# A change to a kernel

A Trainium2 kernel in Tile. Each change is traced through the code before it is run; then its result is given, and at the end why.

## The inputs

From the reference program:

~~~python
D_MODEL = 2048
BATCH = 1
SEQ = 256
DEPTH = 2
N_MIXERS = 2
EPS = 1e-6
CONV_WIDTH = 4
SSD_EXPAND = 2
SSD_D_INNER = SSD_EXPAND * D_MODEL
SSD_HEAD_DIM = 64
SSD_HEADS = SSD_D_INNER // SSD_HEAD_DIM
SSD_GROUPS = 8
SSD_HEADS_PER_GROUP = SSD_HEADS // SSD_GROUPS
SSD_D_STATE = 128
SSD_CHUNK = 128
SSD_BC_WIDTH = SSD_GROUPS * SSD_D_STATE
SSD_CONV_DIM = SSD_D_INNER + 2 * SSD_BC_WIDTH
SSD_PROJ = SSD_D_INNER + SSD_CONV_DIM + SSD_HEADS
ML_D_INNER = 2 * D_MODEL
ML_HEADS = 8
ML_V_DIM = ML_D_INNER // ML_HEADS
ML_QK_DIM = ML_V_DIM // 2
ML_QK_WIDTH = 2 * ML_HEADS * ML_QK_DIM
ML_CHUNK = 64
ML_PROJ = ML_QK_WIDTH + 3 * ML_D_INNER + 2 * ML_HEADS
N_SSD = (DEPTH + 1) // 2
N_ML = DEPTH // 2
kernel_name = "hybrid_ssd_mlstm_adaln_trunk"
F32 = jnp.float32
~~~

The reference program's inputs, by name, type and shape:

~~~text
x: float32 [1, 256, 2048]
c: float32 [1, 2048]
norm_w: float32 [2, 2048]
ada_w: float32 [2, 2048, 6144]
ada_b: float32 [2, 6144]
ssd_w_in: float32 [1, 2048, 10304]
ssd_conv_w: float32 [1, 4, 6144]
ssd_conv_b: float32 [1, 6144]
ssd_dt_bias: float32 [1, 64]
ssd_a_log: float32 [1, 64]
ssd_d: float32 [1, 64]
ssd_norm_w: float32 [1, 4096]
ssd_w_out: float32 [1, 4096, 2048]
ml_w_in: float32 [1, 2048, 16400]
ml_conv_w: float32 [1, 4, 4096]
ml_conv_b: float32 [1, 4096]
ml_igate_b: float32 [1, 8]
ml_fgate_b: float32 [1, 8]
ml_norm_w: float32 [1, 4096]
ml_w_out: float32 [1, 4096, 2048]
final_norm_w: float32 [2048]
~~~

## The kernel

This version passes the check below. Parts that the changes do not touch are left out, as marked.

~~~python
from contextlib import ExitStack
import concourse.bass as bass
import concourse.tile as tile
from concourse import mybir
from concourse.masks import make_identity
from concourse._compat import with_exitstack
F32 = mybir.dt.float32
F32R = mybir.dt.float32r
AF = mybir.ActivationFunctionType
ALU = mybir.AluOpType
P = 128
T = 256
D = 2048
KC = D // P
NG = 8
EPS = 1e-6
_VEC = [("c", 16), ("nw0", 16), ("nw1", 16), ("ab0", 48), ("ab1", 48), ("scw", 192), ("scb", 48),
        ("dsk", 32), ("snw", 32), ("mcw", 128), ("mcb", 32), ("mnw", 32), ("fnw", 16),
        ("dtb", 1), ("alog", 1), ("gb", 1)]
VOFF = {}
_o = 0
for _n, _w in _VEC:
# ... lines 23 to 28 stand in the diff
    PS = bass.MemoryType.PSUM
    cp = ctx.enter_context(tc.tile_pool(name="cp", bufs=1))
    wp = ctx.enter_context(tc.tile_pool(name="wp", bufs=4))
    sp = ctx.enter_context(tc.tile_pool(name="sp", bufs=2))
    pj = ctx.enter_context(tc.tile_pool(name="pj", bufs=4, space=PS))
    pm = ctx.enter_context(tc.tile_pool(name="pm", bufs=4, space=PS))
    uid = [0]
    def nm(s):
        uid[0] += 1
        return f"{s}{uid[0]}"
    def misc():
        return pm.tile([P, 512], F32, tag="ms", name=nm("ms"))
    def act(out, in_, func, **kw):
        nc.scalar.activation(out, in_, func, **kw)
    def stt(out, a, s, b, op0, op1):
        nc.vector.scalar_tensor_tensor(out, a, s, b, op0, op1)
    V = cp.tile([P, NV], F32, tag="V", name="V")
    xT = cp.tile([P, KC, T], F32, tag="xT", name="xT")
    hT = cp.tile([P, KC, 2 * T], F32R, tag="hT", name="hT")
    ident = cp.tile([P, P], F32, tag="ident", name="ident")
    ones = cp.tile([P, P], F32, tag="ones", name="ones")
    mask = cp.tile([P, 384], F32, tag="mask", name="mask")
    nhalf = cp.tile([P, 2], F32, tag="nhalf", name="nhalf")
    cond = cp.tile([P, 16], F32, tag="cond", name="cond")
    mod = [cp.tile([P, 48], F32, tag=f"mod{i}", name=f"mod{i}") for i in range(2)]
    amul = [cp.tile([P, 16], F32, tag=f"am{i}", name=f"am{i}") for i in range(2)]
    def vec(n, i=0, w=1):
        o, _ = VOFF[n]
        return V[:, o + i:o + i + w]
# ... lines 58 to 61 left out
    nc.vector.memset(ones, 1.0)
# ... lines 63 to 67 left out
    tc0 = sp.tile([P, 16], F32, tag="tc0", name="tc0", bufs=1)
    act(tc0, vec("c", 0, 16), AF.Tanh, scale=0.5)
    stt(cond, tc0, 1.0, vec("c", 0, 16), ALU.add, ALU.mult)
# ... lines 71 to 88 stand in the diff
            self.g, self.over = g, False
        def step(self):
            if not self.over:
                try:
                    next(self.g)
                except StopIteration:
                    self.over = True
            return not self.over
    def spawn(g):
        b = Bg(g)
        gens.append(b)
        return b
    def run_bg():
        for b in list(gens):
            b.step()
            if b.over:
                gens.remove(b)
    def finish(bs):
        while not all(b.over for b in bs):
            run_bg()
    acc_tiles = {}
    def ada_work(it):
# ... lines 111 to 133 stand in the diff
            raw = wp.tile([P, 1024], F32, tag="raw", name=nm("raw"), bufs=6)
            nc.sync.dma_start(raw, it["src"][:, 1024 * half:1024 * (half + 1)])
            it["raw"].append(raw)
    def split(it, half):
        hi = wp.tile([P, 1024], F32R, tag="hi", name=nm("hi"))
        lo = wp.tile([P, 1024], F32R, tag="lo", name=nm("lo"))
        r = it["raw"][half]
        act(hi, r, AF.Copy)
        nc.vector.tensor_tensor(lo, r, hi.bitcast(F32), ALU.subtract)
        it[half] = (hi, lo)
# ... lines 144 to 151 stand in the diff
        nc_cols = 1024 // u.nk
        k0 = (it["ti"] * 2 + half) * u.nk
        if u.kind == "fm":
            for b in range(u.nblk):
                bank, off = u.banks[b // 2], (b % 2) * T
                for kk in range(u.nk):
# ... lines 158 to 165 stand in the diff
                    nc.tensor.matmul(o, lo[:, w0:w0 + P], ah, start=False, stop=last, skip_group_check=True)
        else:
            for kk in range(u.nk):
                k = k0 + kk
                ah, al = u.actk(k)
                wh, wl = hi[:, kk * 512:(kk + 1) * 512], lo[:, kk * 512:(kk + 1) * 512]
                for tb in range(2):
                    s = slice(tb * P, (tb + 1) * P)
                    o = u.banks[tb]
# ... lines 175 to 181 stand in the diff
        nc.gpsimd.tensor_tensor(r, v, nhalf, ALU.pow)
        return r
# ... lines 184 to 207 stand in the diff
        rb = st.rstd()
        nc.vector.tensor_copy(rb_sb, rb)
    def h_chunk(layer, k):
        tmp = sp.tile([P, T], F32, tag="t1", name=nm("htmp"), bufs=3)
        sh = mod[layer][:, k:k + 1]
        stt(tmp, xT[:, k, :], amul[layer][:, k:k + 1], rb_sb, ALU.mult, ALU.mult)
        act(hT[:, k, 0:T], tmp, AF.Identity, bias=sh)
        stt(hT[:, k, T:2 * T], tmp, sh, hT[:, k, 0:T].bitcast(F32), ALU.add, ALU.subtract)
    def h_act(k):
        return hT[:, k, 0:T], hT[:, k, T:2 * T]
    def softplus(x, out):
        w = sp.tile([P, 3, T], F32, tag="e6", name=nm("spw"))
        e, z, z2 = w[:, 0, :], w[:, 1, :], w[:, 2, :]
        stt(e, x, -1.0, x, ALU.mult, ALU.min)
        act(e, e, AF.Exp)
        nc.vector.tensor_scalar(z, e, 2.0, None, ALU.add)
# ... lines 224 to 230 left out
        stt(out, x, 0.0, e, ALU.max, ALU.add)
    def silu2(bank, dest2):
        t = sp.tile([P, 2, T], F32, tag="th", name=nm("th"))
        act(t, bank, AF.Tanh, scale=0.5)
        stt(dest2, t, 1.0, bank, ALU.add, ALU.mult)
    def pair(bank):
        return bank.rearrange("p (b t) -> p b t", b=2)
    def gen_z(banks, dest):
        for i, bk in enumerate(banks):
            silu2(pair(bk), dest[:, 2 * i:2 * i + 2, :])
# ... lines 241 to 268 stand in the diff
            y = ytiles[groups[k // 4]]
            return y[:, k % 4, 0:T], y[:, k % 4, T:2 * T]
# ... lines 271 to 282 stand in the diff
        tag = (layer, groups[-1])
        for u in range(4):
            def before(u=u):
                if u == 0:
                    finish([held[layer, g] for g in groups])
            d = op_done(layer, u, st, last)
            def done(banks, d=d, u=u):
                d(banks)
                if u == 3:
                    passes.add(tag)
                    if after:
                        after()
# ... lines 295 to 302 stand in the diff
    acs = cp.tile([P, T], F32, tag="rowA", name="acs")
    dsk = cp.tile([P, 32], F32, tag="dskh", name="dskh")
    nc.vector.tensor_scalar(dsk, vec("dsk", 0, 32), 0.5, None, ALU.mult)
    cbm = {}
    xs_t, sz_t, z_done, x_done, cb_done = {}, {}, {}, {}, {}
# ... lines 308 to 315 stand in the diff
            na = sp.tile([P, 1], F32, tag="na", name="na", bufs=1)
            act(na, vec("alog"), AF.Exp)
            nc.vector.tensor_scalar(na, na, -1.0, None, ALU.mult)
            nc.vector.tensor_scalar(tmp, dt, na, None, ALU.mult)
            for c in range(2):
                s = slice(c * P, (c + 1) * P)
                nc.vector.tensor_tensor_scan(acs[:, s], ones, tmp[:, s], 0.0, ALU.mult, ALU.add)
            cr = tmp[:, 0:P]
            nc.vector.tensor_scalar(cr, acs[:, 0:P], -1.0, acs[:, P - 1:P], ALU.mult, ALU.add)
            yield
            p1, p2 = misc(), misc()
            for c in range(2):
                nc.tensor.transpose(p1[:, c * P:(c + 1) * P], dt[:, c * P:(c + 1) * P], ident)
                nc.tensor.transpose(p2[:, c * P:(c + 1) * P], acs[:, c * P:(c + 1) * P], ident)
            nc.tensor.transpose(p2[:, 2 * P:3 * P], cr, ident)
            nc.vector.tensor_scalar(dtT, p1[:, 0:T].rearrange("p (c h) -> p c h", c=2)[:, :, 0:64],
                                    0.5, None, ALU.mult)
            nc.vector.tensor_copy(acT, p2[:, 0:384].rearrange("p (c h) -> p c h", c=3)[:, :, 0:64])
            yield
# ... lines 335 to 342 stand in the diff
                    nc.tensor.matmul(ps[:, 0:T], bc[:, i, 0:P], bc[:, 2 + i, :], start=True, stop=True)
                    nc.tensor.matmul(ps[:, T:384], bc[:, i, P:T], bc[:, 2 + i, P:T], start=True, stop=True)
                    m = sp.tile([P, 384], F32, tag="cbm", name=nm("cbm"), bufs=3)
                    stt(m, ps[:, 0:384], 0.25, mask, ALU.mult, ALU.mult)
                    cbm[2 * j + i] = m
                    yield
            held["bc", j] = spawn(g())
# ... lines 350 to 367 stand in the diff
            acb[j] = sp.tile([P, 4, T], F32, tag="a4", name=nm("acb"))
            h0 = 8 * g + 4 * j
            for h in range(4):
# ... lines 371 to 373 left out
        def decay(j):
            e = E[j] = sp.tile([P, 4, 384], F32, tag="e6", name=nm("E"))
            for h in range(4):
                hh = 8 * g + 4 * j + h
                a = acb[j][:, h, :]
                act(e[:, h, 0:P], a[:, 0:P], AF.Relu, scale=-1.0, bias=acT[:, 0, hh:hh + 1])
                act(e[:, h, 256:384], a[:, P:T], AF.Relu, scale=-1.0, bias=acT[:, 1, hh:hh + 1])
# ... lines 381 to 387 stand in the diff
        decay(0)
        yield
        yield from gate_ok(lambda: held["bc", g // 2].over and x_done[g].over)
        xs = xs_t[g]
        X = sp.tile([P, 2, 8, 64], F32, tag="s4c", name=nm("X"))
        for tb in range(2):
# ... lines 394 to 463 stand in the diff
        out, e = [], 0
        for i, it in enumerate(w):
            out.append(it)
            while e < len(extra) and (e + 1) * n <= (i + 1) * len(extra):
                out.append(extra[e])
# ... lines 469 to 483 stand in the diff
    G = cp.tile([P, T], F32, tag="rowA", name="G")
    mnw = cp.tile([P, 32], F32, tag="mnwh", name="mnwh")
    nc.vector.tensor_scalar(mnw, vec("mnw", 0, 32), 0.5, None, ALU.mult)
# ... lines 487 to 494 stand in the diff
            act(ip[0:8, :], xx[32:40, :], AF.Copy)
            yield
            nc.vector.tensor_scalar(xx, xx, -1.0, None, ALU.mult)
            softplus(xx, lf)
            yield
            nc.vector.tensor_scalar(lf, lf, -1.0, None, ALU.mult)
            for_scan = sp.tile([P, T], F32, tag="t1", name="onesr", bufs=3)
            nc.vector.memset(for_scan, 1.0)
            bc = xx
            nc.vector.tensor_tensor_scan(bc, for_scan, lf, 0.0, ALU.mult, ALU.add)
            nc.vector.tensor_tensor(ip, ip, bc, ALU.subtract)
            nc.vector.tensor_tensor_scan(G, ip, ip, 0.0, ALU.max, ALU.max)
            nc.vector.tensor_tensor(lf, bc, G, ALU.add)
            yield
            p1, p2 = misc(), misc()
            for c in range(2):
                nc.tensor.transpose(p1[:, c * P:(c + 1) * P], lf[:, c * P:(c + 1) * P], ident)
                nc.tensor.transpose(p2[:, c * P:(c + 1) * P], ip[:, c * P:(c + 1) * P], ident)
            act(eT, p1[:, 0:T].rearrange("p (c h) -> p c h", c=2)[:, :, 0:8], AF.Exp, scale=-1.0)
            nc.vector.tensor_scalar(ncT, p2[:, 0:T].rearrange("p (c h) -> p c h", c=2)[:, :, 0:8],
# ... lines 515 to 521 stand in the diff
        def f(banks):
            qk_t[h] = sp.tile([P, 4, T], F32, tag="a4", name=nm("qk"))
            qk_d[h] = spawn(gen_conv(banks, "mcw", "mcb", [2 * h, 2 * h + 1, 16 + 2 * h, 17 + 2 * h], qk_t[h]))
            held[1, h] = spawn(gen_ml(h))
        return f
    def v_done(h):
        def f(banks):
            v_t[h] = sp.tile([P, 2, 512], F32, tag="s4c", name=nm("v"))
            for tb in range(2):
                act(v_t[h][:, tb, :], banks[tb], AF.Copy)
        return f
    def o_done(h):
        def f(banks):
            to_t[h] = sp.tile([P, 4, T], F32, tag="s4b", name=nm("to"))
            for i in range(2):
                act(to_t[h][:, 2 * i:2 * i + 2, :], pair(banks[i]), AF.Tanh, scale=0.5)
        return f
    def zp_done(h):
        def f(banks):
            zp_t[h] = sp.tile([P, 4, T], F32, tag="s4a", name=nm("zp"))
            zp_d[h] = spawn(gen_z(banks, zp_t[h]))
        return f
    def gen_ml(h):
# ... lines 545 to 549 left out
        EP = sp.tile([P, 2, 384], F32, tag="e6", name=nm("EP"))
        e, pp = EP[:, 0, :], EP[:, 1, :]
# ... lines 552 to 554 left out
        act(e, e, AF.Exp, scale=-1.0)
        stt(e, e, 1.0 / 64, mask, ALU.mult, ALU.mult)
        yield from gate_ok(lambda: qk_d[h].over)
        q, k = qk_t[h][:, 0:2, :], qk_t[h][:, 2:4, :]
        ps = misc()
        for c in range(2):
            nc.tensor.matmul(ps[:, 0:T], k[:, c, 0:P], q[:, c, :], start=(c == 0), stop=(c == 1))
        for c in range(2):
            nc.tensor.matmul(ps[:, T:384], k[:, c, P:T], q[:, c, P:T], start=(c == 0), stop=(c == 1))
        yield
# ... lines 565 to 575 stand in the diff
        yield
        yield from gate_ok(lambda: h in v_t and h in to_t)
        v, to = v_t[h], to_t[h]
        for b in range(4):
            ps = misc()
            nc.tensor.matmul(ps[:, 0:T], v[:, 0, b * P:(b + 1) * P], pp[:, 0:T], start=True, stop=False,
                             skip_group_check=True)
            nc.tensor.matmul(ps[:, P:T], v[:, 1, b * P:(b + 1) * P], pp[:, T:384], start=False, stop=True,
# ... lines 584 to 598 stand in the diff
        yield
        rb = bcast(r)
        yield
        yield from gate_ok(lambda: h in zp_d and zp_d[h].over)
        zp = zp_t[h]
        nc.vector.tensor_tensor(to, to, zp, ALU.mult)
        yield
        if h in (3, 7):
            yield from gate_ok(lambda: (1, h - 1 if h == 3 else 5) in passes)
        ytiles[h] = wp.tile([P, 4, 2 * T], F32R, tag="y", name=nm("y"), bufs=4)
        norm_write(to, rb, lambda i: mnw[:, i:i + 1], 4 * h, ytiles[h])
        yield
    def ml_unit(u, kind, done):
        add_unit(Unit(kind, 4, 2, 4, h_act, done), [wml[u, q] for q in range(4)])
    st2 = RowStat()
    add_unit(Unit("fm", 1, 8, 1, h_act, gates_done), [wgt])
    for h in range(NG):
        ml_unit(4 * h, "fm", qk_done(h))
        ml_unit(4 * h + 1, "tm", v_done(h))
        ml_unit(4 * h + 2, "fm", o_done(h))
        ml_unit(4 * h + 3, "fm", zp_done(h))
        if h == 3:
            add_out_pass(1, (0, 1, 2), st2, False, None, wmo)
    add_out_pass(1, (3, 4, 5), st2, False, None, wmo)
    def final():
        rb = st2.rstd()
        nc.vector.tensor_copy(rb_sb, rb)
        for i in range(4):
            o = sp.tile([P, 4, T], F32, tag=("s4a", "s4b")[i % 2], name=nm("o"))
            for b in range(4):
                k = 4 * i + b
# ... lines 630 to 636 stand in the diff
            halves.append((n, 0))
            halves.append((n, 1))
        else:
            halves.append((n, None))
    LOOK_LOAD, LOOK_SPLIT = 3, 3
    loads = [it for it in items if it["kind"] != "h"]
    for n, it in enumerate(loads):
        it["ln"] = n
    nload = [0]
    def prep(j):
        n, half = halves[j]
        it = items[n]
        if it["kind"] == "h":
            for k in it["ks"]:
                h_chunk(it["layer"], k)
            return
        while nload[0] < min(len(loads), it["ln"] + LOOK_LOAD):
            load(loads[nload[0]])
            nload[0] += 1
        if it["kind"] == "a":
            ada_work(it)
        else:
            split(it, half)
    done_prep = 0
    for j in range(len(halves)):
        n, half = halves[j]
        look = j
        cnt = 0
        while look + 1 < len(halves) and cnt < LOOK_SPLIT:
            look += 1
            if items[halves[look][0]]["kind"] == "w":
                cnt += 1
        while done_prep <= look:
            prep(done_prep)
            done_prep += 1
        if items[n]["kind"] != "w":
            continue
        run_bg()
        mm(items[n], half)
    while gens:
        run_bg()
def _tiles(w, cols, nk):
    import numpy as np
    k, n = w.shape[0], len(cols) * P
    a = np.empty((k, n), w.dtype)
    for i, c in enumerate(cols):
        a[:, i * P:(i + 1) * P] = w[:, c:c + P]
    a = a.reshape(k // (nk * P), nk, P, n)
    return np.ascontiguousarray(a.transpose(0, 2, 1, 3)).reshape(k // (nk * P), P, nk * n)
def _layout(i):
# ... lines 687 to 705 left out
    put("fnw", pk(f(i["final_norm_w"])))
    put("dtb", f(i["ssd_dt_bias"])[0].reshape(64, 1))
    put("alog", f(i["ssd_a_log"])[0].reshape(64, 1))
    o = VOFF["gb"][0]
    vecs[0:8, o] = f(i["ml_fgate_b"])[0]
# ... lines 711 to 717 stand in the diff
    su = [[8192 + 128 * (2 * j + a) for a in range(2)] + [9216 + 128 * (2 * j + a) for a in range(2)]
          for j in range(4)]
    for g in range(8):
        su.append([512 * g + 128 * b for b in range(4)])
        su.append([4096 + 512 * g + 128 * b for b in range(4)])
    wss = np.stack([_tiles(ws, u, 4) for u in su])
# ... lines 724 to 752 left out
~~~

## The check

Each version is built for the chip and then run in the instruction-level simulator with its race detector on. The run must end, and the outputs must be finite and agree with the reference within bounds. A version can fail by a data race, a semaphore race, a deadlock, NaN or inf, wrong values, a read of memory that it has not written, or a refusal by the build. The simulator fills memory that was never written with NaN and refuses most reads of bytes that still belong to an earlier tile. Tile gives a tile its slot at its first write; tiles of one tag take their slots in the order in which the code first writes them, while other ready work may be reordered; a deadlock over slots is found when the kernel is built.

## Change 1, to the kernel above

~~~diff
--- before.py
+++ after.py
@@ -23,6 +23,11 @@
     VOFF[_n] = (_o, _w)
     _o += _w
 NV = _o
+PRE = [("bc", 0), ("x", 0), ("x", 1), ("bc", 1), ("z", 0), ("z", 1), ("x", 2), ("z", 2)]
+POST = [("dt", 0), ("z", 3, (0, 4)), ("x", 3, (0, 8)), ("op", (0, 1, 2), (0, 4)),
+        ("bc", 2), ("z", 4, (1, 2)), ("x", 4, (1, 2)), ("bc", 3, (1, 2)), ("z", 5, (1, 4)), ("x", 5, (1, 4)),
+        ("z", 6, (1, 3)), ("x", 6, (1, 3)), ("z", 7, (1, 3)), ("x", 7, (1, 3)),
+        ("op", (3, 4, 5), (1, 6)), ("op", (6, 7))]
 @with_exitstack
 def trunk_kernel(ctx, tc, xt, vecs, ada, wdt, wss, wso, wgt, wml, wmo, outT):
     nc = tc.nc
@@ -71,18 +76,18 @@
     nc.vector.tensor_scalar(cond, cond, 0.5, None, ALU.mult)
     items = []
     class Unit:
-        def __init__(self, kind, nblk, nk, ntile, actk, done, before=None, bufs_name="pj"):
+        def __init__(self, kind, nblk, nk, ntile, actk, done, before=None, park=None):
             self.kind, self.nblk, self.nk, self.ntile = kind, nblk, nk, ntile
             self.actk, self.done, self.before = actk, done, before
             self.banks = None
-            self.seen = set()
+            self.park = park
             self.ktot = nk * 2 * ntile
     def add_unit(unit, srcs):
         assert len(srcs) == unit.ntile
         for i, s in enumerate(srcs):
             items.append(dict(kind="w", src=s, unit=unit, ti=i))
     def ada_items(layer, cc):
-        return [dict(kind="a", src=ada[layer, cc, q], layer=layer, cc=cc, q=q) for q in range(4)]
+        return [dict(kind="a", src=ada[layer, cc, q], layer=layer, cc=cc, q=q) for q in range(8)]
     gens = []
     class Bg:
         def __init__(self, g):
@@ -111,23 +116,27 @@
         layer, cc, q = it["layer"], it["cc"], it["q"]
         raw = it["raw"]
         if q == 0:
-            acc_tiles[layer, cc] = sp.tile([P, 512], F32, tag="adaacc", name=nm("aacc"), bufs=1)
+            acc_tiles[layer, cc] = sp.tile([P, 1024], F32, tag="adaacc", name=nm("aacc"), bufs=1)
         acc = acc_tiles[layer, cc]
-        for kk in range(4):
-            k = 4 * q + kk
+        for kk in range(2):
+            k = 2 * q + kk
             if k == 0:
-                nc.vector.tensor_scalar(acc, raw[0][:, 0:512], cond[:, 0:1], None, ALU.mult)
+                nc.vector.tensor_scalar(acc, raw[0], cond[:, 0:1], None, ALU.mult)
             else:
-                stt(acc, raw[kk // 2][:, kk % 2 * 512:(kk % 2 + 1) * 512], cond[:, k:k + 1], acc, ALU.mult, ALU.add)
-        if q == 3:
-            ps = misc()
-            for b in range(4):
-                nc.tensor.matmul(ps[:, b:b + 1], acc[:, b * P:(b + 1) * P], ones[:, 0:1], start=True, stop=True)
-            m = mod[layer][:, 4 * cc:4 * cc + 4]
-            nc.vector.tensor_tensor(m, ps[:, 0:4], vec(f"ab{layer}", 4 * cc, 4), ALU.add)
-            if 4 <= cc < 8:
-                j = 4 * cc - 16
-                stt(amul[layer][:, j:j + 4], m, 1.0, vec(f"nw{layer}", j, 4), ALU.add, ALU.mult)
+                stt(acc, raw[kk], cond[:, k:k + 1], acc, ALU.mult, ALU.add)
+        if q == 7:
+            sm = sp.tile([P, 8], F32, tag="asum", name=nm("asum"))
+            for j in range(2):
+                ps = misc()
+                for b in range(4):
+                    sl = slice(b * P, (b + 1) * P)
+                    nc.tensor.transpose(ps[:, sl], acc[:, j * 512 + b * P:j * 512 + (b + 1) * P], ident)
+                    act(ps[:, sl], ps[:, sl], AF.Copy, accum_out=sm[:, 4 * j + b:4 * j + b + 1])
+                o = (4 * cc + 16 * j) if cc < 4 else (32 + 8 * (cc - 4) + 4 * j)
+                m = mod[layer][:, o:o + 4]
+                nc.vector.tensor_tensor(m, sm[:, 4 * j:4 * j + 4], vec(f"ab{layer}", o, 4), ALU.add)
+                if j and cc < 4:
+                    stt(amul[layer][:, 4 * cc:4 * cc + 4], m, 1.0, vec(f"nw{layer}", 4 * cc, 4), ALU.add, ALU.mult)
     def load(it):
         it["raw"] = []
         for half in range(2):
@@ -144,8 +153,9 @@
     def mm(it, half):
         u = it["unit"]
         hi, lo = it.pop(half)
-        if it["ti"] == 0 and half == 0:
-            if u.before:
+        fresh = half == 0 and (it["ti"] == 0 or u.park is not None)
+        if fresh:
+            if u.before and it["ti"] == 0:
                 u.before()
             nb = 2 if u.kind == "tm" else (u.nblk + 1) // 2
             u.banks = [pj.tile([P, 512], F32, tag="pj", name=nm("pj")) for _ in range(nb)]
@@ -158,8 +168,8 @@
                     k = k0 + kk
                     ah, al = u.actk(k)
                     w0 = kk * nc_cols + b * P
-                    first = k == 0 and b % 2 == 0
-                    last = k == u.ktot - 1
+                    first = fresh and kk == 0 and b % 2 == 0
+                    last = kk == u.nk - 1 and half == 1 and (u.park is not None or it["ti"] == u.ntile - 1)
                     o = bank[:, off:off + T]
                     nc.tensor.matmul(o, hi[:, w0:w0 + P], ah, start=first, stop=False, skip_group_check=True)
                     nc.tensor.matmul(o, hi[:, w0:w0 + P], al, start=False, stop=False, skip_group_check=True)
@@ -175,7 +185,17 @@
                     nc.tensor.matmul(o, ah[:, s], wh, start=(k == 0), stop=False)
                     nc.tensor.matmul(o, al[:, s], wh, start=False, stop=False)
                     nc.tensor.matmul(o, ah[:, s], wl, start=False, stop=(k == u.ktot - 1))
-        if it["ti"] == u.ntile - 1 and half == 1:
+        if half == 0:
+            return
+        if u.park is not None:
+            dst = u.park()
+            for i, bk in enumerate(u.banks):
+                if it["ti"] == 0:
+                    act(dst[i], bk, AF.Copy)
+                else:
+                    nc.vector.tensor_tensor(dst[i], dst[i], bk, ALU.add)
+            u.banks = dst
+        if it["ti"] == u.ntile - 1:
             u.done(u.banks)
     def stat_to_bcast(v):
         r = sp.tile([P, 2], F32, tag="rs", name=nm("rs"))
@@ -184,24 +204,26 @@
     def bcast(r):
         dg = sp.tile([P, T], F32, tag="gb", name=nm("dg"))
         for tb in range(2):
-            nc.vector.tensor_scalar(dg[:, tb * P:(tb + 1) * P], ident, r[:, tb:tb + 1], None, ALU.mult)
+            nc.vector.tensor_scalar(dg[:, tb * P:(tb + 1) * P], ones, r[:, tb:tb + 1], None, ALU.mult)
         rb = misc()
-        nc.tensor.matmul(rb[:, 0:T], ones, dg, start=True, stop=True)
+        for tb in range(2):
+            nc.tensor.transpose(rb[:, tb * P:(tb + 1) * P], dg[:, tb * P:(tb + 1) * P], ident)
         return rb[:, 0:T]
+    def token_sq(u, outs):
+        for tb in range(2):
+            ps = misc()
+            for b in range(4):
+                nc.tensor.transpose(ps[:, b * P:(b + 1) * P], u[:, b, tb * P:(tb + 1) * P], ident)
+            act(ps, ps, AF.Square, accum_out=outs[tb])
     class RowStat:
         def __init__(self):
-            self.ps = None
-        def add(self, k):
-            if self.ps is None:
-                self.ps = misc()
-            sq = sp.tile([P, T], F32, tag="t1", name=nm("sq1"), bufs=3)
-            act(sq, xT[:, k, :], AF.Square)
-            for tb in range(2):
-                nc.tensor.matmul(self.ps[:, tb:tb + 1], sq[:, tb * P:(tb + 1) * P], ones[:, 0:1],
-                                 start=(k == 0 and tb == 0), stop=(k == KC - 1), skip_group_check=True)
+            self.ss = sp.tile([P, 2, 4], F32, tag="xss", name=nm("xss"))
+        def add(self, u):
+            token_sq(xT[:, 4 * u:4 * u + 4, :], [self.ss[:, tb, u:u + 1] for tb in range(2)])
         def rstd(self):
             v = sp.tile([P, 2], F32, tag="vs", name=nm("vs"))
-            nc.vector.tensor_scalar(v, self.ps[:, 0:2], 1.0 / D, EPS, ALU.mult, ALU.add)
+            nc.vector.tensor_reduce(v, self.ss, axis=mybir.AxisListType.X, op=ALU.add)
+            nc.vector.tensor_scalar(v, v, 1.0 / D, EPS, ALU.mult, ALU.add)
             return bcast(stat_to_bcast(v))
     rb_sb = cp.tile([P, T], F32, tag="rbs", name="rbs")
     def make_h(layer, st):
@@ -241,28 +263,25 @@
             yield
     def gen_conv(banks, wn, bn, blks, dest):
         for i, bk in enumerate(banks):
+            d = dest[:, 2 * i:2 * i + 2, :]
+            src = pair(bk)
             for j in range(2):
                 cb = blks[2 * i + j]
-                src = bk[:, j * T:(j + 1) * T]
-                d = dest[:, 2 * i + j, :]
-                act(d, src, AF.Identity, scale=vec(wn, 4 * cb + 3), bias=vec(bn, cb))
-                for s in (1, 2, 3):
-                    stt(d[:, s:T], src[:, 0:T - s], vec(wn, 4 * cb + 3 - s), d[:, s:T], ALU.mult, ALU.add)
-            yield
-            silu2(dest[:, 2 * i:2 * i + 2, :], dest[:, 2 * i:2 * i + 2, :])
+                act(d[:, j, :], src[:, j, :], AF.Identity, scale=vec(wn, 4 * cb + 3), bias=vec(bn, cb))
+            for s in (1, 2, 3):
+                t = sp.tile([P, 2, T], F32, tag="th", name=nm("cv"))
+                for j in range(2):
+                    act(t[:, j, s:T], src[:, j, 0:T - s], AF.Copy, scale=vec(wn, 4 * blks[2 * i + j] + 3 - s))
+                nc.vector.tensor_tensor(d[:, :, s:T], d[:, :, s:T], t[:, :, s:T], ALU.add)
+            yield
+            silu2(d, d)
             yield
     def norm_write(w_, rb, nwt, nwi, y):
         for b in range(4):
-            stt(w_[:, b, :], w_[:, b, :], nwt(nwi + b), rb, ALU.mult, ALU.mult)
+            act(w_[:, b, :], w_[:, b, :], AF.Copy, scale=nwt(nwi + b))
+        nc.vector.tensor_tensor(w_, w_, rb.unsqueeze(1).broadcast_to([P, 4, T]), ALU.mult)
         act(y[:, :, 0:T], w_, AF.Copy)
         nc.vector.tensor_tensor(y[:, :, T:2 * T], w_, y[:, :, 0:T].bitcast(F32), ALU.subtract)
-    def sq_sums(u, sqt):
-        act(sqt, u, AF.Square)
-        nc.vector.tensor_tensor(sqt[:, 0:2, :], sqt[:, 0:2, :], sqt[:, 2:4, :], ALU.add)
-        nc.vector.tensor_tensor(sqt[:, 0, :], sqt[:, 0, :], sqt[:, 1, :], ALU.add)
-    def sq_mm(sqt, ps):
-        for tb in range(2):
-            nc.tensor.matmul(ps[:, tb:tb + 1], sqt[:, 0, tb * P:(tb + 1) * P], ones[:, 0:1], start=True, stop=True)
     ytiles = {}
     def y_act(groups):
         def f(k):
@@ -271,12 +290,14 @@
         return f
     def op_done(layer, u, st, last):
         def f(banks):
-            for b in range(4):
-                k = 4 * u + b
-                src = banks[b // 2][:, (b % 2) * T:(b % 2 + 1) * T]
-                stt(xT[:, k, :], src, mod[layer][:, 32 + k:33 + k], xT[:, k, :], ALU.mult, ALU.add)
-                if last:
-                    st.add(k)
+            for i in range(2):
+                t = sp.tile([P, 2, T], F32, tag="th", name=nm("og"))
+                k = 4 * u + 2 * i
+                for j in range(2):
+                    act(t[:, j, :], banks[i][:, j * T:(j + 1) * T], AF.Copy, scale=mod[layer][:, 32 + k + j:33 + k + j])
+                nc.vector.tensor_tensor(xT[:, k:k + 2, :], xT[:, k:k + 2, :], t, ALU.add)
+            if last:
+                st.add(u)
         return f
     held = {}
     def add_out_pass(layer, groups, st, last, waits, w_src, after=None):
@@ -295,8 +316,8 @@
             add_unit(Unit("fm", 4, 2, len(groups), y_act(groups), done, before), [w_src[g, u] for g in groups])
     passes = set()
     st0 = RowStat()
-    for k in range(KC):
-        st0.add(k)
+    for u in range(4):
+        st0.add(u)
     make_h(0, st0)
     dtT = cp.tile([P, 2, 64], F32, tag="dtT", name="dtT")
     acT = cp.tile([P, 3, 64], F32, tag="acT", name="acT")
@@ -308,8 +329,8 @@
     def dt_done(banks):
         def g():
             bk = banks[0][:, 0:T]
-            dt = cp.tile([P, T], F32, tag="rowB", name="dt")
-            tmp = cp.tile([P, T], F32, tag="rowC", name="dtmp")
+            rw = sp.tile([P, 4, T], F32, tag="a4", name="dtrow")
+            dt, tmp = rw[:, 0, :], rw[:, 1, :]
             nc.vector.tensor_scalar(tmp, bk, vec("dtb"), None, ALU.add)
             softplus(tmp, dt)
             yield
@@ -335,8 +356,9 @@
         held["dt"] = spawn(g())
     def bc_done(j):
         def f(banks):
-            bc = sp.tile([P, 4, T], F32, tag="s4c", name=nm("bc"))
             def g():
+                yield from gate_ok(lambda: j == 0 or held[0, 2 * j - 2].over)
+                bc = sp.tile([P, 4, T], F32, tag="s4c", name=nm("bc"))
                 yield from gen_conv(banks, "scw", "scb", [32 + 2 * j, 33 + 2 * j, 40 + 2 * j, 41 + 2 * j], bc)
                 for i in range(2):
                     ps = misc()
@@ -350,18 +372,26 @@
         return f
     def xs_done(g):
         def f(banks):
-            xs_t[g] = sp.tile([P, 4, T], F32, tag="s4b", name=nm("xs"))
-            x_done[g] = spawn(gen_conv(banks, "scw", "scb", [4 * g + b for b in range(4)], xs_t[g]))
+            def conv():
+                yield from gate_ok(lambda: g < 2 or held[0, g - 2].over)
+                xs_t[g] = sp.tile([P, 4, T], F32, tag="s4b", name=nm("xs"))
+                yield from gen_conv(banks, "scw", "scb", [4 * g + b for b in range(4)], xs_t[g])
+            x_done[g] = spawn(conv())
             held[0, g] = spawn(gen_ssd(g))
         return f
     def z_fin(g):
         def f(banks):
-            sz_t[g] = sp.tile([P, 4, T], F32, tag="s4a", name=nm("sz"))
+            if banks[0].space == PS:
+                sz_t[g] = sp.tile([P, 4, T], F32, tag="s4a", name=nm("sz"))
+            else:
+                i = [t for t in PRE].index(("z", g))
+                sz_t[g] = atile[i // 2][:, 1024 * (i % 2):1024 * (i % 2 + 1)].rearrange("p (b t) -> p b t", b=4)
             z_done[g] = spawn(gen_z(banks, sz_t[g]))
         return f
     def gate_ok(cond_fn):
         while not cond_fn():
             yield
+    decayed = set()
     def gen_ssd(g):
         acb, E = [None, None], [None, None]
         def rows(j):
@@ -381,7 +411,7 @@
                 act(e[:, h, P:T], a[:, P:T], AF.Exp, bias=acT[:, 2, hh:hh + 1])
             dg = e.rearrange("p h (c t) -> p h c t", c=3)[:, :, 0:3:2, :]
             act(dg, dg, AF.Exp, scale=-1.0)
-        yield from gate_ok(lambda: held["dt"].over)
+        yield from gate_ok(lambda: "dt" in held and held["dt"].over and (g == 0 or g - 1 in decayed))
         rows(0)
         rows(1)
         yield
@@ -394,70 +424,103 @@
             ps = misc()
             for b in range(4):
                 nc.tensor.transpose(ps[:, b * P:(b + 1) * P], xs[:, b, tb * P:(tb + 1) * P], ident)
-            nc.vector.tensor_tensor(X[:, tb], ps.rearrange("p (h d) -> p h d", h=8),
-                                    dtT[:, tb, 8 * g:8 * g + 8].unsqueeze(2).broadcast_to([P, 8, 64]), ALU.mult)
+            for h in range(8):
+                act(X[:, tb, h, :], ps[:, 64 * h:64 * h + 64], AF.Copy, scale=dtT[:, tb, 8 * g + h:8 * g + h + 1])
         yield
         for j in range(2):
             if j:
                 decay(1)
+                decayed.add(g)
                 yield
             nc.vector.tensor_tensor(E[j], E[j], cbm[g].unsqueeze(1).broadcast_to([P, 4, 384]), ALU.mult)
             yield
+            ps = misc()
+            for h in range(4):
+                o = ps[64 * (h % 2):64 * (h % 2) + 64, T * (h // 2):T * (h // 2) + T]
+                xh = 4 * j + h
+                nc.tensor.matmul(o, X[:, 0, xh, :], E[j][:, h, 0:T], start=True, stop=False, skip_group_check=True)
+                nc.tensor.matmul(o[:, P:T], X[:, 1, xh, :], E[j][:, h, T:384], start=False, stop=True,
+                                 skip_group_check=True)
             for b in range(2):
-                ps = misc()
-                for i in range(2):
-                    h = 2 * b + i
-                    o = ps[64 * i:64 * i + 64, :]
-                    xh = 4 * j + h
-                    nc.tensor.matmul(o[:, 0:T], X[:, 0, xh, :], E[j][:, h, 0:T], start=True, stop=False,
-                                     skip_group_check=True)
-                    nc.tensor.matmul(o[:, P:T], X[:, 1, xh, :], E[j][:, h, T:384], start=False, stop=True,
-                                     skip_group_check=True)
                 bb = 2 * j + b
-                stt(xs[:, bb, :], xs[:, bb, :], dsk[:, 4 * g + bb:4 * g + bb + 1], ps[:, 0:T], ALU.mult, ALU.add)
-                yield
+                act(xs[:, bb, :], xs[:, bb, :], AF.Copy, scale=dsk[:, 4 * g + bb:4 * g + bb + 1])
+            yield
+            nc.vector.tensor_tensor(xs[:, 2 * j:2 * j + 2, :], xs[:, 2 * j:2 * j + 2, :], pair(ps), ALU.add)
+            yield
         yield from gate_ok(lambda: g in z_done and z_done[g].over)
         sz = sz_t[g]
         nc.vector.tensor_tensor(xs, xs, sz, ALU.mult)
-        sq_sums(xs, sz)
-        yield
-        ps = misc()
-        sq_mm(sz, ps)
+        yield
         v = sp.tile([P, 2], F32, tag="vs", name=nm("vs"))
-        nc.vector.tensor_scalar(v, ps[:, 0:2], 1.0 / 512, 4 * EPS, ALU.mult, ALU.add)
+        token_sq(xs, [v[:, tb:tb + 1] for tb in range(2)])
+        nc.vector.tensor_scalar(v, v, 1.0 / 512, 4 * EPS, ALU.mult, ALU.add)
         r = stat_to_bcast(v)
         yield
         rb = bcast(r)
         yield
         if g in (3, 7):
-            yield from gate_ok(lambda: (0, g - 1 if g == 3 else 5) in passes)
+            yield from gate_ok(lambda: (0, 2 if g == 3 else 5) in passes)
         ytiles[g] = wp.tile([P, 4, 2 * T], F32R, tag="y", name=nm("y"), bufs=4)
         norm_write(xs, rb, lambda i: vec("snw", i), 4 * g, ytiles[g])
         yield
-    SS = {"bc": 0}
     st1 = RowStat()
-    ada_q = []
-    def ssd_unit(u, done):
-        add_unit(Unit("fm", 4, 2, 4, h_act, done), [wss[u, q] for q in range(4)])
-    for cc in range(4):
-        items.extend(ada_items(0, cc))
-        items.extend(ada_items(0, cc + 4))
-        items.append(dict(kind="h", layer=0, ks=range(4 * cc, 4 * cc + 4)))
-    n0 = len(items)
-    add_unit(Unit("fm", 1, 8, 1, h_act, dt_done), [wdt])
-    for g in range(NG):
-        if g % 2 == 0:
-            ssd_unit(g // 2, bc_done(g // 2))
-        ssd_unit(4 + 2 * g, z_fin(g))
-        ssd_unit(5 + 2 * g, xs_done(g))
-        if g == 3:
-            add_out_pass(0, (0, 1, 2), st1, False, None, wso)
-    add_out_pass(0, (3, 4, 5), st1, False, None, wso)
+    def ssd_unit(tok, park=None):
+        kind, n = tok
+        if kind == "bc":
+            u, done = n, bc_done(n)
+        elif kind == "z":
+            u, done = 4 + 2 * n, z_fin(n)
+        else:
+            u, done = 5 + 2 * n, xs_done(n)
+        return Unit("fm", 4, 2, 4, h_act, done, park=park), [wss[u, q] for q in range(4)]
     def to_layer1():
         make_h(1, st1)
         for k in range(KC):
             h_chunk(1, k)
-    add_out_pass(0, (6, 7), st1, True, None, wso, after=to_layer1)
+    atile = {}
+    def parker(i):
+        def f():
+            if i // 2 not in atile:
+                atile[i // 2] = wp.tile([P, 2048], F32, tag="y", name=nm("park"), bufs=4)
+            o = 1024 * (i % 2)
+            return [atile[i // 2][:, o + 512 * j:o + 512 * (j + 1)] for j in range(2)]
+        return f
+    pre = [ssd_unit(tok, parker(i)) for i, tok in enumerate(PRE)]
+    def sh_sc(cc):
+        return ada_items(0, cc)
+    items.extend(sh_sc(0))
+    for cc in range(4):
+        items.append(dict(kind="h", layer=0, ks=range(4 * cc, 4 * cc + 4)))
+        nxt = sh_sc(cc + 1) if cc < 3 else []
+        for i, (u, srcs) in enumerate(pre):
+            items.append(dict(kind="w", src=srcs[cc], unit=u, ti=cc))
+            items.extend(nxt[i * 8 // len(pre):(i + 1) * 8 // len(pre)])
+    n0 = len(items)
+    exq = {0: [], 1: []}
+    exq[0] = [a for cc in (4, 5) for a in ada_items(0, cc)]
+    exq[1] = [a for cc in range(4) for a in ada_items(1, cc)]
+    npass = sum(1 for t in POST if t[0] == "op")
+    ip = 0
+    for tok in POST:
+        n = len(items)
+        if tok[0] == "dt":
+            add_unit(Unit("fm", 1, 8, 1, h_act, dt_done), [wdt])
+        elif tok[0] == "op":
+            ip += 1
+            add_out_pass(0, tok[1], st1, ip == npass, None, wso, after=to_layer1 if ip == npass else None)
+        else:
+            add_unit(*ssd_unit(tok[:2]))
+        for q, cnt in tok[2:]:
+            mine, exq[q] = exq[q][:cnt], exq[q][cnt:]
+            new = items[n:]
+            out, e = [], 0
+            for i, it in enumerate(new):
+                out.append(it)
+                while e < len(mine) and (e + 1) * len(new) <= (i + 1) * len(mine):
+                    out.append(mine[e])
+                    e += 1
+            items[n:] = out + mine[e:]
+    assert not exq[0] and not exq[1], (len(exq[0]), len(exq[1]))
     def interleave(start, extra, upto=None):
         w = items[start:]
         n = len(w) if upto is None else upto
@@ -469,15 +532,6 @@
                 e += 1
         out.extend(extra[e:])
         items[start:] = out
-    ex = [a for cc in range(8, 12) for a in ada_items(0, cc)]
-    n1 = len(items)
-    first = 2 + 4 * 10
-    tail0 = items[n0 + first:]
-    del items[n0 + first:]
-    interleave(n0, ex)
-    n2 = len(items)
-    items.extend(tail0)
-    interleave(n2, [a for cc in range(8) for a in ada_items(1, cc)], upto=len(tail0) - 10)
     m1 = len(items)
     eT = cp.tile([P, 2, 8], F32, tag="eT", name="eT")
     ncT = cp.tile([P, 2, 8], F32, tag="ncT", name="ncT")
@@ -487,8 +541,8 @@
     def gates_done(banks):
         def g():
             bk = banks[0][:, 0:T]
-            xx = cp.tile([P, T], F32, tag="rowB", name="gx")
-            lf = cp.tile([P, T], F32, tag="rowC", name="lf")
+            rw = sp.tile([P, 4, T], F32, tag="a4", name="gaterow")
+            xx, lf = rw[:, 0, :], rw[:, 1, :]
             ip = sp.tile([P, T], F32, tag="t1", name="ip", bufs=3)
             nc.vector.tensor_scalar(xx, bk, vec("gb"), None, ALU.add)
             nc.vector.memset(ip, 0.0)
@@ -515,7 +569,6 @@
                                     -1.0, None, ALU.mult)
             yield
         held["gates"] = spawn(g())
-    cT_pos = cp.tile([P, 2, 8], F32, tag="cTp", name="cTp")
     qk_t, v_t, to_t, zp_t = {}, {}, {}, {}
     qk_d, o_d, zp_d = {}, {}, {}
     def qk_done(h):
@@ -565,11 +618,12 @@
         nc.vector.tensor_tensor(pp, ps[:, 0:384], e, ALU.mult)
         yield
         dps = misc()
-        nc.tensor.matmul(dps[:, 0:1], pp[:, 0:P], ones[:, 0:1], start=True, stop=True)
-        nc.tensor.matmul(dps[:, 1:2], pp[:, P:T], ones[:, 0:1], start=True, stop=False)
-        nc.tensor.matmul(dps[:, 1:2], pp[:, T:384], ones[:, 0:1], start=False, stop=True)
+        nc.tensor.transpose(dps[:, 0:P], pp[:, 0:P], ident)
+        nc.tensor.transpose(dps[:, P:T], pp[:, P:T], ident)
+        nc.tensor.transpose(dps[:, T:384], pp[:, T:384], ident)
         den = sp.tile([P, 2], F32, tag="den", name=nm("den"))
-        nc.vector.tensor_copy(den, dps[:, 0:2])
+        act(dps[:, 0:P], dps[:, 0:P], AF.Copy, accum_out=den[:, 0:1])
+        act(dps[:, P:384], dps[:, P:384], AF.Copy, accum_out=den[:, 1:2])
         stt(den, den, -1.0, den, ALU.mult, ALU.max)
         nc.vector.tensor_tensor(den, den, eT[:, :, h], ALU.max)
         nc.vector.reciprocal(den, den)
@@ -584,15 +638,13 @@
                              skip_group_check=True)
             stt(to[:, b, :], to[:, b, :], 1.0, ps[:, 0:T], ALU.add, ALU.mult)
             yield
-        sqt = sp.tile([P, 4, T], F32, tag="e6", name=nm("sq"))
-        sq_sums(to, sqt)
-        yield
-        ps = misc()
-        sq_mm(sqt, ps)
+        ss = sp.tile([P, 2], F32, tag="ss2", name=nm("ss2"))
+        token_sq(to, [ss[:, tb:tb + 1] for tb in range(2)])
+        yield
         v2 = sp.tile([P, 2], F32, tag="vs", name=nm("vs"))
         r2 = sp.tile([P, 2], F32, tag="r2", name=nm("r2"))
         nc.vector.tensor_tensor(r2, den, den, ALU.mult)
-        stt(v2, ps[:, 0:2], 1.0 / 512, r2, ALU.mult, ALU.mult)
+        stt(v2, ss, 1.0 / 512, r2, ALU.mult, ALU.mult)
         nc.vector.tensor_scalar(v2, v2, 4 * EPS, None, ALU.add)
         r = stat_to_bcast(v2)
         nc.vector.tensor_tensor(r, r, den, ALU.mult)
@@ -630,7 +682,7 @@
                 stt(o[:, b, :], xT[:, k, :], vec("fnw", k), rb_sb, ALU.mult, ALU.mult)
             nc.sync.dma_start(outT[:, 4 * i:4 * i + 4, :], o)
     add_out_pass(1, (6, 7), st2, True, None, wmo, after=final)
-    interleave(m1, [a for cc in range(8, 12) for a in ada_items(1, cc)], upto=40)
+    interleave(m1, [a for cc in (4, 5) for a in ada_items(1, cc)], upto=40)
     halves = []
     for n, it in enumerate(items):
         if it["kind"] == "w":
@@ -711,7 +763,10 @@
     vecs[32:40, o] = f(i["ml_igate_b"])[0]
     xt = np.ascontiguousarray(f(i["x"])[0].T.reshape(KC, P, T).transpose(1, 0, 2))
     aw = f(i["ada_w"])
-    ada = np.ascontiguousarray(aw.reshape(2, 4, 4, P, 12, 512).transpose(0, 4, 1, 3, 2, 5)).reshape(2, 12, 4, P, 2048)
+    ac = [np.r_[512 * c:512 * c + 512, D + 512 * c:D + 512 * c + 512] for c in range(4)]
+    ac += [np.arange(2 * D + 1024 * c, 2 * D + 1024 * c + 1024) for c in range(2)]
+    ada = np.stack([np.stack([aw[l][:, c].reshape(8, 2, P, 1024).transpose(0, 2, 1, 3).reshape(8, P, 2048)
+                              for c in ac]) for l in range(2)])
     ws = f(i["ssd_w_in"])[0]
     wdt = np.zeros((P, 16, P), np.float32)
     wdt[:, :, 0:64] = ws[:, 10240:10304].reshape(16, P, 64).transpose(1, 0, 2)
~~~

### Trace

1. The diff, hunk by hunk.
 - PRE and POST: unit order, plus counts of ada items to mix in.
 - Unit/ada_items: `park` added; 8 ada items per cc.
 - ada_work: [P,1024] accumulator; sums by transposes in "ms" banks with `accum_out`; writes `mod` and `amul`.
 - mm: `fresh`, start/stop flags, parking of "pj" banks into SBUF.
 - bcast, token_sq, RowStat: transposes replace ones-matmuls; new tag "xss".
 - gen_conv, norm_write, op_done: ScalarE scaling plus wide VectorE `tensor_tensor`; tag "th" in gen_conv and op_done.
 - `st0.add` is called four times; dt rows move to "a4".
 - bc_done, xs_done, z_fin: gates added, tiles created later, parked z used in place.
 - gen_ssd: `decayed` gate, four heads in one bank, new statistics.
 - Item list: parks on tag "y", POST loop; the old interleaves are removed.
 - Gate rows on "a4"; gen_ml sums by transposes; tag "ss2"; last interleave with cc 4 and 5.
 - Host: ada repacked.

2. Does the host packing match ada_work? `reshape(8, 2, P, 1024).transpose(0, 2, 1, 3)` gives q, p, kk, column, so raw[kk] holds input block k = 2q+kk, as `cond[:, k:k + 1]` expects. For cc < 4 the columns are 512 of shift and 512 of scale, going to mod at 4cc and 16+4cc. For cc 4 and 5 they go to 32..39 and 40..47. The mapping agrees.

3. Do the counts run out exactly? Layer 0 takes 4+8+4 = 16 = 2·8. Layer 1 takes 2+2+2+4+4+3+3+3+3+6 = 32 = 4·8. The assert holds.

4. Parked mm flags: with a park, each item takes fresh banks; start at kk == 0 on even b, stop on half 1. For b odd, start is False: the even block's start cleared the bits of the whole bank, so the odd columns overwrite first. The PSUM page of the Trainium skill states this zero region, and the groups use disjoint columns. The sum over four ti is then formed by `act` and VectorE adds. It closes.

5. Slots of "y": four parks hold (bc0,x0), (x1,bc1), (z0,z1), (x2,z2); each is 8 KiB per partition, as a y tile is. Could ytiles[0] wait on itself? Park 0 ends when the conv of bc0 and x0 have read it, both before gen_ssd(0) reaches norm_write. ytiles[1] can take park 1, whose last reader bc1 waits only for `held[0, 0].over`. ytiles[2] can take park 2, last read by gen_ssd(0) and (1). ytiles[3] is gated on pass 2, and x2 and z2 are consumed by gen_ssd(2) before that. No cycle appears.

6. Four heads in one bank: h=0 uses partitions 0–63, columns 0:256; h=2 uses the same quadrants, columns 256:512, with start=True. Its clear touches only bits, and h=0's group has already finished in TensorE program order, so no sum is lost. Heads 1 and 3 use the other two quadrants. `pair(ps)` index b equals h//2, matching xs block 2j+b. Closed.

7. Statistics: token_sq transposes four 128-column blocks into one bank and sums 512 squares per token; RowStat adds four such sums, 2048 features, then divides by D. The scale 1/512 in gen_ssd fits as well. The three "xss" tiles are first written at separate times.

8. Who writes the `mod` columns that op_done now reads, and when? op_done(0,u) uses `scale=mod[layer][:, 32 + k + j:33 + k + j]` with k = 4u+2i, so u=0 reads 32..35, u=1 reads 36..39, u=2 reads 40..43, u=3 reads 44..47. Columns 32..39 come from cc=4 at q=7, columns 40..47 from cc=5 at q=7.

9. Placement of those items. `exq[0]` is cc4 q0..7, then cc5 q0..7. `("z", 3, (0, 4))` takes cc4 q0..3. `("x", 3, (0, 8))` takes cc4 q4..7 and cc5 q0..3. `("op", (0, 1, 2), (0, 4))` takes cc5 q4..7. Thus cc=4 is complete before the pass, and cc=5 is not.

10. Inside the pass, new has 4 units × 3 tiles = 12 items, mine has 4. The test `(e + 1) * len(new) <= (i + 1) * len(mine)` is 12(e+1) <= 4(i+1), so ada items fall after i = 2, 5, 8 and 11. q=7 of cc5 stands after i=11, the pass's last weight item. Unit u=2 owns i = 6, 7, 8 and calls `u.done` in mm of i=8, half 1.

11. Does the look-ahead bring q=7 forward in time? At j = (i=8, half 1) the loop advances until `cnt` reaches LOOK_SPLIT = 3, counting only "w" halves: the ada item after i=8 (q=6), then 9/0, 9/1, 10/0. It stops there. prep has run q=6 but not q=7, which is after 11/1. Raising loads early by LOOK_LOAD starts only DMAs; `ada_work` is called by prep.

12. So at the op_done of u=2 in layer 0, the instructions reading mod[0][:, 40:44] are traced before the only printed writers of those columns. Tile derives dependencies from that order: the later write becomes a write after the read, so it cannot supply the value. u=3 is different: at i=11, half 1 the look-ahead passes the following q=7 item, so 44..47 are written in time.

13. Could another line fill columns 40..43 first? `mod` is created in "cp" with bufs=1. The printed writers are ada_work's `tensor_tensor(m, ...)` only; cc 0..3 reach columns 0..31. Lines 58–61 and 63–67 are left out, and nothing printed points to a fill of mod there. The first read is therefore of unwritten bytes.

14. Remaining places briefly. Layer 1 gate items cc 4 and 5 are interleaved over the first 40 items after m1, before its first pass. Layer 1 cc 0..3 end in the op pass (3,4,5), before `to_layer1`. Dt and gate rows on "a4" are written before they are read. ScalarE and VectorE accesses to PSUM are fp32.

15. Weighing: the read of mod[0][:, 40:44] is fixed by item order and met on every schedule, in the first output pass. Slot cycles and bank clears closed. The forecast is a read of memory that was never written.

Verdict before the run: it reads memory that it has not written, or goes out of bounds (chance of passing: 4 in 100).

### Result

The version read memory that it had not written, or went out of bounds.

~~~text
RuntimeError: Attempt to read data for sbuf tensor mod0_78 (id: 14) accessed memory that's uninitialized
~~~

## Trying a fix

Step 12 found this fault: `mod0_78` is the tile `mod0`, whose columns 40:44 the op_done of u=2 reads before cc=5 q=7 writes them. The message names no columns. A repair must finish all 16 layer-0 ada items before the first output pass; the POST counts decide that.

~~~diff
--- before.py
+++ after.py
@@ -25,5 +25,5 @@
 NV = _o
 PRE = [("bc", 0), ("x", 0), ("x", 1), ("bc", 1), ("z", 0), ("z", 1), ("x", 2), ("z", 2)]
-POST = [("dt", 0), ("z", 3, (0, 4)), ("x", 3, (0, 8)), ("op", (0, 1, 2), (0, 4)),
+POST = [("dt", 0), ("z", 3, (0, 8)), ("x", 3, (0, 8)), ("op", (0, 1, 2)),
         ("bc", 2), ("z", 4, (1, 2)), ("x", 4, (1, 2)), ("bc", 3, (1, 2)), ("z", 5, (1, 4)), ("x", 5, (1, 4)),
         ("z", 6, (1, 3)), ("x", 6, (1, 3)), ("z", 7, (1, 3)), ("x", 7, (1, 3)),
~~~

8 + 8 = 16 items keeps the assert true, and two ada items now follow each weight item of z3 and x3. Both gate groups are traced before the pass, and layer 1 already has its 16 gate items before its first pass. No tile is added. The risk is a changed order on "raw" and "ms", or wrong values or a race that the stopped run hid in the many rewritten parts; neither shows in the printed code. Chance of passing: 77 in 100.

The patched version passed the check.

The patched version passed, so the fault is cured and no second one stopped the run; it was not run on a chip. "A repair must finish all 16 layer-0 ada items before the first output pass" is too strong: cc=5 q=7 need only be prepared before the `op_done` of u=2, which could be inside the pass. The patch gives up the mixing of four ada items into that pass.

## Why change 1 failed

The rule comes from the check: memory must be written before it is read, and Tile can only order a write that is traced later behind the read. In the kernel before the change, `interleave(n0, ex)` spread the 16 gate items over 42 items, the last one after the pass's first item, before u=0 ended. A chip (not run) would be harmed too: by the code, the projection that is added to the residual would be scaled by leftover bytes.

The trace in hindsight. Steps 8 to 12 decided it and hold. Step 13 rested on the left-out lines 58–61 and 63–67; the message names `mod0` but no columns, and together with the pass after a change of the POST counts alone it bears out that those lines do not fill the columns read. The failing run stopped on `mod0` and did not test the bank clears and statistics of steps 6 and 7. The patched version keeps them and its outputs agreed with the reference, so they are borne out as part of the whole, not one by one. It also got past the build, as step 5 expected of the slots. The trace named no second fault, and the run showed none.

To carry over. When producer items are interleaved by a count into a consumer's item list, compute the position of the last producer and, with the look-ahead, check that it is traced before each unit's first read of the columns it writes.
